# A change to a kernel

A Trainium2 kernel in raw Bass. Each change is traced through the code before it is run; then its result is given, and at the end why.

## The inputs

From the reference program:

~~~python
D_MODEL = 1024
BATCH = 1
SEQ = 1024
DEPTH = 2
DEC_BATCH = 8
DEC_SEQ = 1
PAST_LEN = 2048
PAGE_SIZE = 128
N_EVEN = (DEPTH + 1) // 2
N_ODD = DEPTH // 2
H_A = 4
DK_A = D_MODEL // 8
DV_A = D_MODEL // 8
CONV_A = 4
CHUNK_A = 64
H_B = 8
DH_B = D_MODEL // 16
Q_BLOCK = 128
FORGET_BIAS = 9.0
D_CONV = D_MODEL
CONV_C = 31
N_MEM = 256
H_X = 4
DH_X = D_MODEL // H_X
D_FF = 4 * D_MODEL
EPS = 1e-6
W_QK_A = H_A * DK_A
W_V_A = H_A * DV_A
W_B = H_B * DH_B
W_CONV_A = 2 * W_QK_A + W_V_A
OFF_ZA = W_CONV_A
OFF_AA = OFF_ZA + W_V_A
OFF_BA = OFF_AA + H_A
OFF_QB = OFF_BA + H_A
OFF_KB = OFF_QB + W_B
OFF_VB = OFF_KB + W_B
OFF_FB = OFF_VB + W_B
P_EVEN = OFF_FB + H_B
kernel_name = 'hybrid_gdn_fox_conformer_step'
F32 = jnp.float32
~~~

The reference program's inputs, by name, type and shape:

~~~text
x_prompt: float32 [1, 1024, 1024]
x_sample: float32 [8, 1, 1024]
mem_prompt: float32 [1, 256, 1024]
cache_fox_k: float32 [1, 160, 128, 8, 64]
cache_fox_v: float32 [1, 160, 128, 8, 64]
cache_fox_logf: float32 [1, 160, 128, 8]
page_table: int32 [8, 16]
state_gdn: float32 [1, 8, 4, 128, 128]
state_gdn_conv: float32 [1, 8, 3, 1536]
state_cfm_conv: float32 [1, 8, 30, 1024]
cache_mem_k: float32 [2, 8, 256, 4, 256]
cache_mem_v: float32 [2, 8, 256, 4, 256]
norm_mix: float32 [2, 1024]
w_in_e: float32 [1, 1024, 3600]
conv_a: float32 [1, 4, 1536]
a_log: float32 [1, 4]
dt_bias: float32 [1, 4]
gnorm_a: float32 [1, 128]
b_f: float32 [1, 8]
w_out_e: float32 [1, 1024, 1024]
w_pw1: float32 [1, 1024, 2048]
b_pw1: float32 [1, 2048]
w_dw: float32 [1, 31, 1024]
b_dw: float32 [1, 1024]
ln_g: float32 [1, 1024]
ln_b: float32 [1, 1024]
w_pw2: float32 [1, 1024, 1024]
norm_mem: float32 [2, 1024]
norm_x: float32 [2, 1024]
w_xq: float32 [2, 1024, 1024]
w_xkv: float32 [2, 1024, 2048]
w_xo: float32 [2, 1024, 1024]
norm_f: float32 [2, 1024]
w_up: float32 [2, 1024, 4096]
w_down: float32 [2, 4096, 1024]
norm_out: float32 [1024]
~~~

## The kernel

This version passes the check below. Parts that the changes do not touch are left out, as marked.

~~~python
from contextlib import ExitStack, contextmanager
import concourse.bass as bass
from concourse import mybir
P = 128
D = 1024
KC = D // P
SEQ, NB = 1024, 8
T = SEQ + NB
N3 = T // 3
QT = SEQ // P
PAST, PAGE = 2048, 128
NPG = PAST // PAGE
HA, HB, DHB = 4, 8, 64
# ... lines 14 to 18 left out
ARENA = 5 * KC * T + 2688 + 6144
# ... lines 20 to 55 left out
class Steps:
    def __init__(self, eng, sem):
        self.eng, self.sem, self.n, self.at = eng, sem, 0, None
    def link(self, ins):
        self.n += 1
        ins.then_inc(self.sem, 1)
        self.eng.wait_ge(self.sem, self.n if self.at is None else self.at + self.n)
    def lag(self, ins):
        self.n += 1
        ins.then_inc(self.sem, 1)
        self.eng.wait_ge(self.sem, self.n - 1 if self.at is None else self.at + (self.n - 1))
# ... lines 67 to 74 left out
def build(nc, xT_in, memT_in, vecs_in, x_spill, wall, wallb, wgate_in, st_gconv_in, st_cconv_in, pages_in, kpool, vpool, fpool, st_gdn,
          cmk, cmv, yT, fkT, fv, flf, gdn_p, gconv, gkeep, gdn_s, cconv, ckeep, mkT, mv):
    ctx = ExitStack()
    with ctx:
        def sb(name, shape, dt=F32):
            return ctx.enter_context(nc.sbuf_tensor(name, shape, dt))
        def sem(name):
            return ctx.enter_context(nc.semaphore(name))
# ... lines 83 to 85 left out
        XW = KC * T
        xT = at("xT", 0, [P, KC, T])
        aT = at("aT", XW, [P, KC, T])
        big = at("big", 2 * XW, [P, 12, T])
        hT = at("hT", 2 * XW + 12 * T, [P, KC, T])
        wk = at("wk", 3 * XW + 12 * T, [P, 8850])
# ... lines 92 to 94 left out
        h_hi = at("h_hi", ARENA - 6144 - 2 * XW, [P, KC, T], F32R)
        h_lo = at("h_lo", ARENA - 6144 - XW, [P, KC, T], F32R)
# ... lines 97 to 100 left out
        la = at("la", XW, [P, 2 * XW + 2688])
        vec = sb("vec", [P, NVEC])
        ident = sb("ident", [P, P])
        ones = sb("ones", [P, P])
        masks = sb("masks", [P, 14 * P])
        upper, later, strict, neg_qk, neg_ji, page_later, lev0T = (masks[:, n * P:(n + 1) * P] for n in range(7))
        lev = masks[:, 7 * P:].rearrange("p (s n) -> p s n", n=P)
        gt = sb("gt", [P, 9, 11, 4])
# ... lines 109 to 118 left out
        ps = ctx.enter_context(nc.psum_tensor("ps", [P, 8, 512], F32))
        def v(name, c=0, n=1):
            return vec[:, VOFF[name][0] + c:VOFF[name][0] + c + n]
        def part(buf, off, *shape):
            n = 1
            for s in shape:
                n *= s
            flat = buf[:, off:off + n]
            if len(shape) == 1:
                return flat
            names = "abcd"[:len(shape)]
            return flat.rearrange(f"p ({' '.join(names)}) -> p {' '.join(names)}",
                                  **{a: s for a, s in zip(names[1:], shape[1:])})
        bigf = big[:, :, :].rearrange("p a b -> p (a b)")
        hTf = hT[:, :, :].rearrange("p a b -> p (a b)")
        aTf = aT[:, :, :].rearrange("p a b -> p (a b)")
        psf = ps[:, :, :].rearrange("p a b -> p (a b)")
# ... lines 136 to 144 left out
        stored = sem("stored")
        act_steps, dve_steps, pool_steps = sem("act_steps"), sem("dve_steps"), sem("pool_steps")
        nm_sq, nm_add, nm_sum, nm_rt, nm_rc, nm_bc, nm_cp, nm_out, nm_t, nm_hi = (sem("nm_" + n) for n in (
            "sq", "add", "sum", "rt", "rc", "bc", "cp", "out", "t", "hi"))
        w_split = sem("w_split")
        n_stored = [0]
        S = {}
        def pool_consts(pool):
# ... lines 153 to 165 left out
            for s in range(7):
                b = 1 << s
                half = lev[:, s, :].rearrange("p (k t r) -> p k t r", t=2, r=b)[:, :, 0, :]
# ... lines 169 to 185 left out
            for n in range(2):
                for m in range(2):
                    link(g.affine_select(out=strips[:, n, :], in_=strips[:, n, :], compare_op=ALU.not_equal, fill=1.0,
                                         base=-32 * (2 * m + n), pattern=[[-1, 32]], channel_multiplier=1))
            link(g.memset(head_rows, 1.0))
            link(g.affine_select(out=head_rows[:, 0:1], in_=head_rows[:, 0:1], compare_op=ALU.is_ge, fill=0.0,
                                 base=P // 2 - 1, pattern=[[0, 1]], channel_multiplier=-1))
            link(g.affine_select(out=head_rows[:, 1:2], in_=head_rows[:, 1:2], compare_op=ALU.is_ge, fill=0.0,
                                 base=-P // 2, pattern=[[0, 1]], channel_multiplier=1))
# ... lines 195 to 247 left out
        sq, acc0, rbc0 = part(wk, 0, 2, T), part(wk, 2 * T, T), part(wk, 3 * T, T)
# ... lines 249 to 252 left out
        X_NORM, M_NORM, F_NORM = (2, 7), (1, 6), (3, 8)
        OUT0 = {n: 8 * n for n in range(10)}
        SPLIT = {2: 0, 3: 1, 4: 2, 5: 3, 7: 4, 8: 5}
        SPREAD_AT = {1: 3584, 6: 3584, 2: 2048, 7: 2048}
# ... lines 257 to 270 left out
        def pe_sums(pe, n, width):
            acc = bufs(n)[1]
            pe.wait_ge(nm_add, 8 * (n + 1))
            if n:
                pe.wait_ge(nm_cp, n)
# ... lines 276 to 279 left out
        def pe_spread(pe, n, width):
            base = SPREAD_AT.get(n, 0)
# ... lines 282 to 286 left out
        def act_norm(act, n, src, width, wait):
# ... lines 288 to 292 left out
        def act_square(act, n, src, width, c):
            if c >= 2:
                act.wait_ge(nm_add, 8 * n + c - 1)
            nc.scalar.activation(bufs(n)[0][:, c % 2, 0:width], src[:, c, :], ACT.Square).then_inc(nm_sq, 1)
# ... lines 297 to 301 left out
        def act_spread(act, n, width):
            base, rbc = SPREAD_AT.get(n, 0), bufs(n)[2]
# ... lines 304 to 308 left out
            ins.then_inc(nm_cp, 1)
# ... lines 310 to 312 left out
        def act_hi(act, n, c):
# ... lines 314 to 316 left out
            nc.scalar.activation(h_hi[:, c, :], tt[:, c % 2], ACT.Copy).then_inc(nm_hi, 1)
# ... lines 318 to 329 left out
        def dve_norm(dve, n, width, residual_of=None):
            sq, acc, rbc = bufs(n)
            if residual_of is None:
                for c in range(KC):
                    dve.wait_ge(nm_sq, 8 * n + c + 1)
                    if c == 0:
                        nc.vector.tensor_copy(acc[:, 0:width], sq[:, 0, 0:width]).then_inc(nm_add, 1)
# ... lines 337 to 340 left out
            else:
# ... lines 342 to 344 left out
                with dve.Fori(0, 2) as i:
                    for j in range(4):
# ... lines 347 to 351 left out
                        nc.vector.tensor_tensor(acc, acc, sq[:, j % 2], ALU.add).then_inc(nm_add, 1)
# ... lines 353 to 357 left out
        def dve_mixed_norms(dve, l, name):
            m, x, g0 = M_NORM[l], X_NORM[l], GROUP0[name]
            sqm_, accm_, _ = bufs(m)
            sq, acc, _ = bufs(x)
            S["dve"].link(nc.vector.memset(acc, 0.0))
            dve.wait_ge(psum_free, g0)
            for c in range(KC):
# ... lines 365 to 367 left out
                if c == 0:
                    for k in range(KC):
# ... lines 370 to 372 left out
                        else:
                            nc.vector.tensor_tensor(accm_, accm_, sqm_[:, k % 2], ALU.add).then_inc(nm_add, 1)
                        dve.wait_ge(nm_add, 8 * m + k + 1)
# ... lines 376 to 381 stand in the diff
                    dve_scale(dve, m, m_raw, m_n, NMEM, f"norm_mem{l}")
            dve_root(dve, x, T)
        def dve_scale(dve, n, src, dst, width, gain):
            rbc = bufs(n)[2]
            dve.wait_ge(nm_cp, n + 1)
            if n not in SPLIT:
                for c in range(KC):
                    nc.vector.scalar_tensor_tensor(out=dst[:, c, :], in0=src[:, c, :], scalar=v(gain, c), in1=rbc[:, 0:width],
# ... lines 390 to 403 left out
        def pe_product(pe, name, pairs, src, width, wait_src):
            wait_src(pe)
            p0, g0 = PAIR0[name], GROUP0[name]
            cols = [(n * N3, N3) for n in range(3)] if width == T else [(0, width)]
            with pe.Fori(0, pairs) as i:
                for s in range(2):
                    pe.wait_ge(w_loaded[s], i * 16 + 16 * (p0 + 1))
                    for o in range(2):
                        j = 2 * s + o
                        st = (g0 + j) % 2
                        pe.wait_ge(psum_free, i * 4 + (g0 + j - 1))
                        for k in range(KC):
                            for n, (c0, cn) in enumerate(cols):
# ... lines 417 to 431 stand in the diff
            with pe.Fori(0, rounds) as i:
                for j in range(4):
                    pe.wait_ge(w_split, i * 4 + (t0 + j + 3))
                    pe.wait_ge(psum_free, i * 4 + (g0 + j - 1))
                    product3_tile(pe, j, hi, lo, wait_src if j == 0 else None)
        def pe_product3_mem(pe, name, l, hi, lo, wait_src):
            t0, g0 = TILE0[name], GROUP0[name]
            for j in range(8):
                if j == 3:
                    pe_sums(pe, M_NORM[l], NMEM)
                elif j == 4:
# ... lines 443 to 449 stand in the diff
                for j in range(4):
                    eng.wait_ge(psum_ready, i * 4 + (g0 + j + 1))
                    op(i, j, (g0 + j) % 2).then_inc(psum_free, 1)
# ... lines 453 to 461 left out
        def store(pool, dst, src):
            n_stored[0] += 1
            pool.dma_start(dst, src).then_inc(stored, 16)
# ... lines 465 to 489 left out
        gates_ready, gates_u, gates_exp, gates_done = (sem(n) for n in (
# ... lines 491 to 493 left out
        G_G, G_GC, G_RQ, G_RK, G_RQE, G_RKB, G_B, G_BE, G_KD, G_EL, G_E = range(11)
# ... lines 495 to 519 left out
        def act_gate_sums(act):
            act.wait_ge(gates_u, 2)
            for src, dst in ((G_GC, G_E), (G_KD, G_KD), (G_EL, G_EL)):
                nc.scalar.activation(gt[:, :, dst, :], gt[:, :, src, :], ACT.Exp).then_inc(gates_exp, 1)
        def dve_gates(dve):
# ... lines 525 to 549 left out
            vv.tensor_tensor(gt[:, :, G_G, :], h[:, :, 0:4], coef, ALU.mult).then_inc(gates_done, 1)
# ... lines 551 to 559 left out
            vv.tensor_tensor(gt[:, :, G_KD, :], gt[:, :, G_EL, :], gt[:, :, G_GC, :], ALU.subtract).then_inc(gates_u, 1)
# ... lines 561 to 695 left out
        fs = {n: sem("fs_" + n) for n in fs_names}
        xTf = xT[:, :, :].rearrange("p a b -> p (a b)")
# ... lines 698 to 820 left out
        def act_fox_values(act, i):
            act.wait_ge(fs["free"], i * 8 + 42)
            nc.scalar.activation(s_out, ps[:, 6, :], ACT.Copy).then_inc(fs["pvc"], 1)
        def act_fox_turned(act, i):
# ... lines 825 to 829 left out
            ins.then_inc(fs["pvc"], 1)
        def dve_fox_rows(dve):
# ... lines 832 to 838 left out
            vv.tensor_reduce(s_tot, s_lft.rearrange("p (t h) -> p h t", h=HB), AX.X, ALU.add).then_inc(fs["lftot"], 1)
# ... lines 840 to 845 left out
        def dve_key_scores(dve, i, j, link):
            vv = nc.vector
            for s in range(2):
                q = 2 * (j % 2) + s
                dve.wait_ge(fs[f"ring{s}"], i * 256 + 64 * (j + 1))
                dve.wait_ge(fs["free"], i * 8 + (2 * j + s + 2))
                link(vv.tensor_tensor(s_prod.rearrange("p (g n) -> p g n", g=4), s_ring[:, s, :, :],
                                      s_qb[:, ds(i * 2 + j // 2, 1), :].to_broadcast([P, 4, 512]), ALU.mult))
                vv.tensor_reduce(s_sc[:, ds(i * 2 + j // 2, 1), 4 * q:4 * q + 4, :].rearrange("p a g h -> p (a g h)"),
                                 s_prod.rearrange("p (x n) -> p x n", n=DHB), AX.X, ALU.add).then_inc(fs["free"], 1)
        def dve_fox_soft(dve):
            link, vv = S["dve"].link, nc.vector
            dve.wait_ge(fs["free"], 34)
# ... lines 859 to 871 left out
            vv.tensor_reduce(s_sum, s_sc.rearrange("p b g h -> p b h g"), AX.X, ALU.add).then_inc(fs["by_dve"], 1)
# ... lines 873 to 879 left out
        def dve_fox_out(dve):
            link, vv = S["dve"].link, nc.vector
            dve.wait_ge(fs["pvc"], NB)
            for t in range(2):
                half = slice(64 * t, 64 * t + 64)
                link(vv.tensor_tensor(s_pv[half], s_v[half], heads_even_odd(s_sn, t)[half], ALU.mult))
                vv.tensor_tensor(aT[half, 4:8, SEQ:T], s_pv[half], s_o.rearrange("p b (c t) -> p t c b", t=2)[half, t],
                                 ALU.add).then_inc(fs["out"], 1)
        conv_done, conv_st, conv_pad, conv_silu = (sem("conv_" + n) for n in ("done", "st", "pad", "silu"))
# ... lines 889 to 891 left out
        def pool_conv(pool):
            pool.wait_ge(stored, 16 * 5)
# ... lines 894 to 896 left out
        def act_conv(act):
            g0 = GROUP0["conv"]
            act.wait_ge(conv_pad, 1)
            with act.Fori(0, 3) as i:
                for j in range(4):
                    st = (g0 + j) % 2
# ... lines 903 to 905 left out
                    nc.scalar.activation(thirds(c_raw[:, 3:T + 3]), psum_set(st), ACT.Copy).then_inc(psum_free, 1)
# ... lines 907 to 909 left out
        def dve_conv(dve):
            vv, g0, w0 = nc.vector, GROUP0["conv"], VOFF["conv_a"][0]
            dve.wait_ge(stored, 16 * 5)
            dve.wait_ge(conv_st, 16)
            dve.wait_ge(fs["qbc"], 2)
            dve.sem_inc(fs["free"], 2)
            with S["dve"].loop(3, 4 * 9) as i:
                link = S["dve"].link
                for j in range(4):
                    dve.wait_ge(psum_free, i * 4 + (g0 + j + 1))
                    chunk = big[:, ds(i * 4 + j, 1), :].rearrange("p a n -> p (a n)")
                    for t in range(CA):
# ... lines 922 to 927 left out
                        link(vv.scalar_tensor_tensor(out=chunk[:, SEQ:T], in0=row, scalar=tap, in1=chunk[:, SEQ:T],
                                                     op0=ALU.mult, op1=ALU.add))
                        ins = vv.scalar_tensor_tensor(out=chunk[:, 0:SEQ], in0=c_raw[:, t:t + SEQ], scalar=tap,
                                                      in1=chunk[:, 0:SEQ], op0=ALU.mult, op1=ALU.add)
# ... lines 932 to 934 left out
                    dve_key_scores(dve, i, j, link)
            for j in range(4):
# ... lines 937 to 943 stand in the diff
            for h in range(heads):
                if h >= 2:
                    act.wait_ge(l2_ps, n0 + h - 1)
                nc.scalar.activation(sq[:, h % 2, :], src[:, h, :], ACT.Square).then_inc(l2_sq, 1)
            act.wait_ge(l2_ps, n0 + heads)
            nc.scalar.activation(l_st[:, 0:9 * heads], ps[:, 6, 0:9 * heads], ACT.Sqrt, bias=eps[:, 0:1], scale=scale)\
                .then_inc(l2_rt, 1)
        def pe_squares(pe, n0, heads, sq):
            for h in range(heads):
                pe.wait_ge(l2_sq, n0 + h + 1)
                for t in range(9):
                    ins = nc.tensor.matmul(ps[:, 6, h * 9 + t:h * 9 + t + 1], sq[:, h % 2, tile_at[t]:tile_at[t] + P],
                                           ones[:, 0:1], start=True, stop=True)
                ins.then_inc(l2_ps, 1)
        def dve_norm_gates(dve):
# ... lines 959 to 965 left out
            vv.tensor_tensor(gt[:, :, G_RKB, :], gt[:, :, G_RK, :], gt[:, :, G_B, :], ALU.mult).then_inc(l2_rt, 1)
        gd = {n: sem("gd_" + n) for n in ("bc", "pre", "ex", "p", "lt", "ac", "kb", "b1", "b", "ed", "x", "xc", "e", "u", "uc",
                                          "ws", "vn", "su", "o", "oc", "s", "fill", "l")}
        Q8 = 2 * HA * P
        ROUNDS = QT // 2
# ... lines 971 to 973 left out
        kn, kb, qn, qg, vn, ktok, vb, kbg = (quad(hTf, n) for n in range(8))
# ... lines 975 to 981 left out
        KN, QN, KB, QG, CUM = range(5)
# ... lines 983 to 1008 left out
        def half(ap, s, t):
# ... lines 1010 to 1018 left out
        def pool_gdn(pool):
# ... lines 1020 to 1024 left out
            def refill():
                g.tensor_copy(E_, over8(ident[:, :]))
                g.tensor_copy(D_, over8(ident[:, :])).then_inc(gd["fill"], 1)
            refill()
            for r in range(ROUNDS):
# ... lines 1030 to 1033 left out
                g.tensor_tensor(split(kbg), split(ktok), per_token(G_BE, r), ALU.mult).then_inc(gd["kb"], 1)
                g.tensor_tensor(split(kd), split(ktok), per_token(G_KD, r), ALU.mult).then_inc(gd["kb"], 1)
                for s in range(2, 7):
# ... lines 1037 to 1042 left out
                    if s == 3:
                        pool.wait_ge(gd["ac"], 3 * r + 3)
                        g.tensor_tensor(split(vb), split(vtok), per_token(G_B, r), ALU.mult).then_inc(gd["kb"], 1)
# ... lines 1046 to 1049 left out
        def pe_gdn(pe):
# ... lines 1051 to 1055 left out
            def spread(group):
                if group is None:
                    return
                kind, r, a = group
# ... lines 1060 to 1063 left out
                for h in range(HA):
                    ins = mm(to[:, h, :], cc(KIND[kind], r, 4 * a + h).to_broadcast([P, P]),
                             (upper if kind == CUM else ident)[:, :], start=True, stop=True)
                ins.then_inc(gd["bc"], 1)
# ... lines 1068 to 1073 stand in the diff
                    pe.wait_ge(gd["uc"], 2 * r)
                each(lambda x: mm(P01[:, x, :], kn[:, x, :], kb[:, x, :], start=True, stop=True), "p")
                if r:
                    pe.wait_ge(gd["oc"], 2 * r)
                each(lambda x: nc.tensor.transpose(P45[:, x, :], kn[:, x, :], ident[:]), "p")
# ... lines 1079 to 1085 left out
                if r:
                    pe.wait_ge(fs["pvc"], 2 * r)
# ... lines 1088 to 1115 left out
                for a in range(2):
# ... lines 1117 to 1119 left out
                    if a:
                        pe.wait_ge(gd["oc"], 2 * r + 1)
                    for x in hs:
                        mm(bank4(5)[:, x % 4, :], S_[:, x % 4, :], qg[:, x, :], start=(x == hs[0]), stop=False)
                    pe.wait_ge(gd["vn"], 2 * r + a + 1)
                    each(lambda x: mm(bank4(2)[:, x % 4, :], kd[:, x, :], vn[:, x, :], start=True, stop=True), "su", hs)
                    each(lambda x: mm(bank4(5)[:, x % 4, :], vn[:, x, :], AT[:, x, :], start=False, stop=(x == hs[-1])), "o", hs)
        def act_gdn(act):
# ... lines 1128 to 1139 left out
            for r in range(ROUNDS):
                act.wait_ge(gd["p"], 5 * r + 2)
                if r:
                    act.wait_ge(gd["e"], 11 * r)
                    act.wait_ge(gd["kb"], 3 * r)
                    act.wait_ge(gd["vn"], 2 * r)
# ... lines 1146 to 1155 left out
                for s in range(1, 7):
                    act.wait_ge(gd["x"], 6 * r + s)
                    copy(half(X_, s, 1), bank_half(0, s)).then_inc(gd["xc"], 1)
# ... lines 1159 to 1169 left out
                for a in range(2):
                    act.wait_ge(gd["o"], 2 * r + a + 1)
                    copy(big[:, 8:12, tokens(r, a)], bank4(5)).then_inc(gd["oc"], 1)
        def dve_gdn(dve):
            vv = nc.vector
            link = S["dve"].link
            def take(group):
                if group is None:
                    return
                kind, r, a = group
                n = N_GROUP[group]
                bank = bank4(1 + 2 * (n % 3))
                dve.wait_ge(gd["bc"], n + 1)
                if kind == CUM:
                    for h in range(HA):
                        ins = vv.scalar_tensor_tensor(out=DT[:, 4 * a + h, :], in0=bank[:, h, :], scalar=cc(G_GC, r, 4 * a + h),
                                                      in1=neg_ji[:], op0=ALU.subtract, op1=ALU.add)
                else:
                    to, lo = {KN: (kn, 4), QN: (qn, 0), KB: (kb, 4), QG: (qg, 0)}[kind]
                    ins = vv.tensor_tensor(to[:, 4 * a:4 * a + 4, :], big[:, lo:lo + 4, tokens(r, a)], bank, ALU.mult)
                ins.then_inc(gd["pre"], 1)
            dve.wait_ge(l2_rt, 2)
# ... lines 1192 to 1197 stand in the diff
                vv.tensor_tensor(LT, P01, DT, ALU.mult).then_inc(gd["lt"], 1)
                dve.wait_ge(gd["lt"], 2 * r + 1)
                dve.wait_ge(gd["fill"], r + 1)
# ... lines 1201 to 1204 left out
                vv.tensor_tensor(odd(E_), odd(over8(ident[:, :])), tmp, ALU.subtract).then_inc(gd["ed"], 1)
# ... lines 1206 to 1215 left out
                vv.tensor_tensor(even(D_), even(over8(ident[:, :])), tmp, ALU.subtract).then_inc(gd["ed"], 1)
                for s in range(1, 7):
# ... lines 1218 to 1220 left out
                    vv.tensor_tensor(half(E_, s, 1), half(E_, s, 1), bank_half(2, s), ALU.subtract).then_inc(gd["ed"], 1)
                    if s < 6:
                        dve.wait_ge(gd["e"], 11 * r + 2 * s)
                        vv.tensor_tensor(half(D_, s, 0), half(D_, s, 0), bank_half(4, s), ALU.subtract).then_inc(gd["ed"], 1)
                    take(behind_d(r)[s - 1])
                for a in range(2):
                    dve.wait_ge(gd["ws"], 2 * r + a + 1)
                    dve.wait_ge(gd["uc"], 2 * r + 2)
                    vv.tensor_tensor(vn[:, 4 * a:4 * a + 4, :], u_[:, 4 * a:4 * a + 4, :], bank4(4), ALU.subtract)\
                        .then_inc(gd["vn"], 1)
                    dve.wait_ge(gd["su"], 2 * r + a + 1)
                    dve.wait_ge(gd["s"], 2 * r + a + 1)
                    for h in range(HA):
# ... lines 1234 to 1335 stand in the diff
                at_chunk(xT, i * 4 + j), at_chunk(xT, i * 4 + j), psum_set(st), ALU.add))
        q32 = la[:, 0:XW].rearrange("p (c t) -> p c t", c=KC)
        m_raw, m_n = part(la, 0, KC, NMEM), part(la, 2048, KC, NMEM)
        m_k, m_v = part(la, XW, KC, NMEM), part(la, XW + 2048, 2, D)
        x_ring = part(la, 12352, 2, 2, D)
        xa = {n: sem("xa_" + n) for n in ("mem", "q", "qs", "s", "m", "e", "p", "t", "tc", "o", "oc", "col",
                                          "qb", "qbc", "oh", "free", "by_dve", "by_pe", "ex", "pv",
                                          "pvc", "ring0", "ring1", "vr0", "vr1")}
        x_q = part(la, 2 * XW, 2, KC, P)
        x_p = part(la, 12352, 2, HX, NMEM)
        x_t = part(la, 14400, 2, KC, P)
        x_st = part(la, 18576, 2, 3, HX)
        k_ring, r_prod, r_qb = part(xTf, 0, 2, 2, D), part(xTf, 4 * D, 2, D), part(xTf, 6 * D, 2, D)
        r_pad = part(la, 2 * XW, NB, 2, NB * HX)
        r_out = part(la, 2 * XW + 512, 512)
# ... lines 1351 to 1364 stand in the diff
        V_SEMS = ("ring0", "ring1", "vr0", "vr1")
        def pe_memory(pe, l):
            t0, g0 = TILE0[f"mk{l}"], GROUP0[f"mk{l}"]
# ... lines 1368 to 1373 stand in the diff
                pe.wait_ge(w_loaded[j], 16 * (NPAIRS + (t0 + t) // 2 + 1))
                pe.wait_ge(psum_free, g0 + t - 1)
                if t < 8:
# ... lines 1377 to 1387 left out
            pool.dma_start(m_raw, memT_in).then_inc(xa["mem"], 16)
        def pool_cross(pool, l):
            if l == 0:
# ... lines 1391 to 1396 stand in the diff
            store(pool, mv[l].rearrange("(t p) n -> p t n", p=P), m_v)
            pool.wait_ge(nm_out, OUT0[X_NORM[l]] + 8)
            store(pool, x_spill, xT[:])
            split_tiles(pool, f"xq{l}")
            xo = TILE0[f"xo{l}"]
            pool_split(pool, xo, xo + 2)
            pool.wait_ge(stored, 16 * n_stored[0])
# ... lines 1404 to 1411 left out
            with pool.Fori(0, 3) as r:
                for e in range(2):
                    pool.wait_ge(xa["s"], r * 2 + (8 * l + e + 1))
                    nc.gpsimd.tensor_copy(x_q[:, e], q32[:, :, ds(r * 256 + (2 + e) * P, P)]).then_inc(xa["qs"], 1)
                    pool.wait_ge(xa["free"], r * 2 + (8 * l + e + 1))
                    key_row(ds(r * 2 + (2 + e), 1), e)
            for b in range(NB):
                if b < 2:
                    pool.wait_ge(xa["free"], 8 * l + 7 + b)
                elif b < 4:
                    pool.wait_ge(xa["oc"], 8 * l + 10)
# ... lines 1423 to 1430 left out
        def pe_cross(pe, l):
# ... lines 1432 to 1457 left out
            def values(r, e):
                pe.wait_ge(xa["tc"], r * 2 + (8 * l + e + 2))
                pe.wait_ge(xa["oc"], r * 2 + (8 * l + e + 2))
# ... lines 1461 to 1483 left out
            pe.wait_ge(xa["oc"], 8 * l + 10)
            pe.wait_ge(xa["q"], 8 * l + 9)
            pe.wait_ge(xa["by_dve"], 5 * l + 1)
            nc.tensor.transpose(ps[0:32, 2, 0:P], r_mx.rearrange("p b h -> p (b h)"), ident[:]).then_inc(xa["by_pe"], 1)
# ... lines 1488 to 1491 left out
            mm(ps[:, 2, 128:160], ones[:], r_sum.rearrange("p b h -> p (b h)"), start=True, stop=True).then_inc(xa["by_pe"], 1)
# ... lines 1493 to 1501 left out
            pe.wait_ge(xa["pvc"], 2 * l + 1)
# ... lines 1503 to 1506 left out
            pe.wait_ge(xa["pvc"], 2 * l + 2)
# ... lines 1508 to 1560 left out
        def dve_cross(dve, l):
# ... lines 1562 to 1571 left out
            def rest(r, e):
                cols = slice(None), slice(None), ds(r * 256 + e * P, P)
# ... lines 1574 to 1582 left out
                dve.sem_inc(xa["free"], 1)
# ... lines 1584 to 1650 left out
        def by_chunk(sem_, base):
            return lambda pe, k: pe.wait_ge(sem_, base + k + 1)
# ... lines 1653 to 1701 left out
        def act_conv_out(act):
            for n in range(8):
                c, half = 4 + n // 2, n % 2
# ... lines 1705 to 1747 left out
        def dve_conformer(dve):
# ... lines 1749 to 1764 left out
            dve.wait_ge(cm["st"], 16)
# ... lines 1766 to 1781 left out
            with S["dve"].loop(2, 2 * 36) as i:
                lag = S["dve"].lag
# ... lines 1784 to 1799 left out
                dve.sem_inc(cm["out"], 2)
            lag = S["dve"].lag
            dve.wait_ge(cm["glu"], 10)
            for c in (4, 6):
# ... lines 1804 to 1809 left out
                dve.sem_inc(cm["out"], 2)
# ... lines 1811 to 1833 left out
        def act_mean(act):
# ... lines 1835 to 1837 left out
            nc.scalar.activation(rbc1, psf[:, 0:T], ACT.Copy).then_inc(cm["by_act"], 1)
# ... lines 1839 to 1862 left out
        def _(pool):
# ... lines 1864 to 1870 left out
            store(pool, flf[SEQ:T, :], lf[P - NB:P, QT, :])
# ... lines 1872 to 1874 left out
            pool.wait_ge(conv_silu, 12)
            store(pool, gkeep, st_gconv_in.rearrange("p c j b -> p c (j b)")[:, :, NB:])
            store(pool, ckeep.rearrange("p c (b j) -> p c b j", b=NB), st_cconv_in[:, :, :, 1:])
# ... lines 1878 to 1890 stand in the diff
            pool_gates(pool)
            pool.wait_ge(cm["out"], 8)
            store(pool, cconv, d_tail)
# ... lines 1894 to 1896 left out
            pool.wait_ge(stored, 16 * n_stored[0])
# ... lines 1898 to 1901 left out
            pool.wait_ge(stored, 16 * n_stored[0])
        @block.scalar
        def _(act):
# ... lines 1905 to 1918 left out
            act_conv(act)
            epilogue(act, "z", 1, lambda i, j, st: nc.scalar.activation(at_chunk(aT, i * 4 + j), psum_set(st), ACT.Silu))
            act_squares(act, big, 8, 1.0, qk_sq, qk_st)
# ... lines 1922 to 1933 stand in the diff
                act_norm(act, F_NORM[l], xT, T, behind(f"xo{l}"))
                act_scale(act, F_NORM[l])
                for g in range(FF_GROUPS):
# ... lines 1937 to 1950 left out
        def _(dve):
# ... lines 1952 to 1958 left out
            dve_conv(dve)
            dve_fox_soft(dve)
# ... lines 1961 to 1969 stand in the diff
                dve_mixed_norms(dve, l, ("out", "pw2")[l])
                dve_scale(dve, X_NORM[l], xT, None, T, f"norm_x{l}")
# ... lines 1972 to 1991 left out
        def _(pe):
# ... lines 1993 to 2003 left out
            pe_squares(pe, 0, 8, qk_sq)
            pe_fox_soft(pe)
# ... lines 2006 to 2012 stand in the diff
                pe_product3(pe, f"xq{l}", 2, h_hi, h_lo, by_chunk(nm_out, OUT0[X_NORM[l]]))
                pe_cross(pe, l)
                pe_product3(pe, f"xo{l}", 2, h_hi, h_lo, at_once((xa["oc"], 8 * l + 10), (xa["pvc"], 2 * l + 2)))
# ... lines 2016 to 2027 left out
def kernel(**inputs):
# ... lines 2029 to 2032 left out
    def cols(x, c):
# ... lines 2034 to 2087 left out
    args = {k: nc.dram_tensor(k, x.shape, mybir.dt.from_np(x.dtype), kind="ExternalInput").ap() for k, x in arrays.items()}
    args.update({k: nc.dram_tensor(k, s, F32, kind="ExternalOutput").ap() for k, s in outs.items()})
    args["x_spill"] = nc.dram_tensor("x_spill", (P, KC, T), F32, kind="Internal").ap()
# ... lines 2091 to 2105 left out
~~~

## The check

Each version is built for the chip and then run in the instruction-level simulator with its race detector on. The run must end, and the outputs must be finite and agree with the reference within bounds. A version can fail by a data race, a semaphore race, a deadlock, NaN or inf, wrong values, a read of memory that it has not written, or a refusal by the build. The simulator fills memory that was never written with NaN and refuses most reads of bytes that still belong to an earlier tile.

## Change 1, to the kernel above

~~~diff
--- before.py
+++ after.py
@@ -376,6 +376,8 @@
                 dve.wait_ge(nm_sq, 8 * x + c + 1)
                 dve.wait_ge(nm_add, 8 * x + c)
                 nc.vector.tensor_tensor(acc, acc, sq[:, c % 2], ALU.add).then_inc(nm_add, 1)
+                if l == 0 and c >= 4:
+                    dve_row_states(dve, c - 4)
                 if c == 1:
                     dve_root(dve, m, NMEM)
                 elif c == 2:
@@ -417,15 +419,15 @@
                                 ins = nc.tensor.matmul(ps[:, 3 * st + n, 0:cn], w[:, s, k, o * P:(o + 1) * P],
                                                        src[:, k, c0:c0 + cn], start=(k == 0), stop=(k == KC - 1))
                         ins.then_inc(psum_ready, 1)
-        def product3_tile(pe, j, hi, lo, wait_src=None):
-            for k in range(KC):
+        def product3_tile(pe, j, hi, lo, wait_src=None, chunks=range(KC)):
+            for k in chunks:
                 if wait_src is not None:
                     wait_src(pe, k)
                 for n_pass, (wt, src) in enumerate(((w_hi, hi), (w_hi, lo), (w_lo, hi))):
                     for n in range(3):
                         ins = nc.tensor.matmul(ps[:, 3 * (j % 2) + n, 0:N3], wt[:, j % 2, k, :],
-                                               src[:, k, n * N3:(n + 1) * N3], start=(k == 0 and n_pass == 0),
-                                               stop=(k == KC - 1 and n_pass == 2))
+                                               src[:, k, n * N3:(n + 1) * N3], start=(k == chunks[0] and n_pass == 0),
+                                               stop=(k == chunks[-1] and n_pass == 2))
             ins.then_inc(psum_ready, 1)
         def pe_product3(pe, name, rounds, hi, lo, wait_src):
             t0, g0 = TILE0[name], GROUP0[name]
@@ -443,7 +445,11 @@
                     pe_spread(pe, M_NORM[l], NMEM)
                 pe.wait_ge(w_split, t0 + j + 3)
                 pe.wait_ge(psum_free, g0 + j - 1)
-                product3_tile(pe, j, hi, lo, wait_src if j == 0 else None)
+                if name == "out" and j == 1:
+                    pe.wait_ge(gn["u"], HA + 1)
+                product3_tile(pe, j, hi, lo, wait_src if j == 0 else None, CAT if name == "out" else range(KC))
+                if name == "out" and j >= 4:
+                    pe_row_values(pe, j - 4)
         def epilogue(eng, name, pairs, op):
             g0 = GROUP0[name]
             with eng.Fori(0, pairs) as i:
@@ -937,7 +943,8 @@
                 dve_key_scores(dve, 3, j, S["dve"].link)
         l2_sq, l2_ps, l2_rt = sem("l2_sq"), sem("l2_ps"), sem("l2_rt")
         l2_n = [0]
-        l_st, l_rc = part(wk, 2100, 72), part(wk, 2180, 72)
+        gtf = gt[:, :, :, :].rearrange("p t k h -> p (t k h)")
+        l_st, l_rc = part(gtf, 96, 72), part(gtf, 168, 72)
         qk_sq, qk_st, qk_rc = part(hTf, 0, 2, T), part(wk, 7440, 72), part(wk, 7520, 72)
         def act_squares(act, src, heads, scale, sq, l_st):
             n0 = l2_n[0]
@@ -1068,6 +1075,7 @@
             pe.wait_ge(l2_rt, 2)
             for group in spread_of(0):
                 spread(group)
+            pe_row_factors(pe)
             for r in range(ROUNDS):
                 pe.wait_ge(gd["pre"], 8 if r == 0 else all_spread(r - 1))
                 if r:
@@ -1192,6 +1200,7 @@
             vv.memset(S_, 0.0).then_inc(gd["s"], 1)
             for group in spread_of(0):
                 take(group)
+            dve_row_factors(dve)
             for r in range(ROUNDS):
                 dve.wait_ge(gd["p"], 5 * r + 1)
                 dve.wait_ge(gd["ex"], 2 * r + 2)
@@ -1234,102 +1243,138 @@
                         ins = vv.scalar_tensor_tensor(out=S_[:, h, :], in0=S_[:, h, :], scalar=cc(G_EL, r, 4 * a + h),
                                                       in1=bank4(2)[:, h, :], op0=ALU.mult, op1=ALU.add)
                     ins.then_inc(gd["s"], 1)
-        gs = {n: sem("gs_" + n) for n in ("st", "cb", "n", "ps", "vn", "vr", "out")}
+        gs = {n: sem("gs_" + n) for n in ("st", "cb", "ps", "vn", "vr", "out")}
         NS = HA * NB
-        st = part(hTf, 0, NB, HA, P)
-        g_cb = part(wk, 4400, 6, HA, NB)
-        g_q, g_k, g_vb, g_qk, g_vn = (part(wk, 4600 + 32 * n, HA, NB) for n in range(5))
-        g_pair = part(wk, 4800, HA, NB, 2)
-        KINDS = (G_RQ, G_RK, G_RQE, G_BE, G_B, G_EL)
+        st_in = part(xTf, 0, NB, HA, P)
+        st_q = [part(la, 5120 + 1024 * q, 8, P) for q in range(3)] + [part(masks, 0, 8, P)]
+        g_rows = part(wk, 2048, 11 * HA, NB)
+        g_cb = part(wk, 7932, 11, HA, NB)
+        g_q, g_k, g_vb, g_qk, g_vn = (part(wk, 8284 + 32 * n, HA, NB) for n in range(5))
+        g_pair = part(wk, 8444, HA, NB, 2)
+        r_k, r_el, r_vn = (part(gtf, 32 * n, HA, NB) for n in range(3))
         def pool_gdn_rows(pool):
+            pool.wait_ge(fs["free"], 66)
+            pool.dma_start(st_in.rearrange("p b h n -> p (b h) n"), st_gdn.rearrange("b h p n -> p (b h) n"))\
+                .then_inc(gs["st"], 16)
             pool.wait_ge(gd["s"], QT + 1)
             store(pool, gdn_p, S_)
-            pool.dma_start(st.rearrange("p b h n -> p (b h) n"), st_gdn.rearrange("b h p n -> p (b h) n"))\
-                .then_inc(gs["st"], 16)
+            pool.wait_ge(gs["vn"], 2)
             pool.wait_ge(fs["out"], 2)
             pool.dma_start(xT[:], xT_in).then_inc(fs["back"], 16)
+        def pool_row_states(pool):
+            for q in range(4):
+                pool.dma_start(st_q[q], st_gdn[2 * q:2 * q + 2].rearrange("b h p n -> p (b h) n")).then_inc(gs["st"], 16)
+        kept = {}
+        def pool_keep_states(pool):
+            pool.wait_ge(gs["out"], 4)
+            for q in range(4):
+                store(pool, gdn_s[:, 8 * q:8 * q + 8], st_q[q])
+            kept["states"] = 16 * n_stored[0]
+        def pe_row_factors(pe):
+            pe.wait_ge(gs["cb"], 1)
+            nc.tensor.matmul(ps[:, 7, 0:352], ones[:], g_rows.rearrange("p k b -> p (k b)"), start=True, stop=True)\
+                .then_inc(gs["ps"], 1)
         def pe_gdn_rows(pe):
-            pe.wait_ge(gd["oc"], QT)
-            for n, kind in enumerate(KINDS):
-                for h in range(HA):
-                    ins = nc.tensor.matmul(ps[:, 7, (n * HA + h) * NB:(n * HA + h + 1) * NB],
-                                           gt[:, QT, kind, h:h + 1].to_broadcast([P, P]), ident[:, P - NB:P],
-                                           start=True, stop=True)
-            ins.then_inc(gs["cb"], 1)
             pe.wait_ge(gs["st"], 16)
-            pe.wait_ge(gs["n"], 1)
+            pe.wait_ge(gs["cb"], 2)
+            pe.wait_ge(fs["pvc"], 2 * ROUNDS)
             for h in range(HA):
                 for b in range(NB):
-                    nc.tensor.matmul(ps[:, 6, 2 * (h * NB + b):2 * (h * NB + b) + 2], st[:, b, h, :], g_pair[:, h, b, :],
+                    nc.tensor.matmul(ps[:, 6, 2 * (h * NB + b):2 * (h * NB + b) + 2], st_in[:, b, h, :], g_pair[:, h, b, :],
                                      start=True, stop=True)
             nc.tensor.matmul(ps[:, 7, 256:288], ones[:], g_qk.rearrange("p h b -> p (h b)"), start=True, stop=True)\
                 .then_inc(gs["ps"], 1)
-            pe.wait_ge(gs["vn"], 1)
-            for h in range(HA):
-                for b in range(NB):
-                    x = b * HA + h
-                    ins = nc.tensor.matmul(psf[:, x * P:x * P + P], g_vn[:, h, b:b + 1].to_broadcast([P, P]), ident[:],
-                                           start=True, stop=True)
+        def pe_row_values(pe, q):
+            pe.wait_ge(gs["vn"], 2)
+            pe.wait_ge(nm_cp, M_NORM[0] + 1)
+            if q:
+                pe.wait_ge(gs["out"], q)
+            for n in range(8):
+                b, h = 2 * q + n // HA, n % HA
+                ins = nc.tensor.matmul(psf[:, 3072 + n * P:3072 + (n + 1) * P], r_vn[:, h, b:b + 1].to_broadcast([P, P]),
+                                       ident[:], start=True, stop=True)
             ins.then_inc(gs["vr"], 1)
+        def dve_row_factors(dve):
+            link, vv = S["dve"].link, nc.vector
+            vv.tensor_tensor(g_rows, gt[:, QT, :, :].rearrange("p k (h b) -> p (k h) b", b=1).to_broadcast([P, 11 * HA, NB]),
+                             ident[:, P - NB:P].rearrange("p (a b) -> p a b", a=1).to_broadcast([P, 11 * HA, NB]), ALU.mult)\
+                .then_inc(gs["cb"], 1)
+            dve.wait_ge(gs["ps"], 1)
+            link(vv.tensor_copy(g_cb.rearrange("p k h b -> p (k h b)"), ps[:, 7, 0:352]))
+            cols = big[:, :, SEQ:T]
+            link(vv.tensor_tensor(g_q, cols[:, 0:4], g_cb[:, G_RQ], ALU.mult))
+            link(vv.tensor_tensor(g_k, cols[:, 4:8], g_cb[:, G_RK], ALU.mult))
+            link(vv.tensor_tensor(g_pair[:, :, :, 1], cols[:, 0:4], g_cb[:, G_RQE], ALU.mult))
+            link(vv.tensor_tensor(g_pair[:, :, :, 0], g_k, g_cb[:, G_BE], ALU.mult))
+            link(vv.tensor_tensor(g_vb, cols[:, 8:12], g_cb[:, G_B], ALU.mult))
+            vv.tensor_tensor(g_qk, g_q, g_k, ALU.mult).then_inc(gs["cb"], 1)
         def dve_gdn_rows(dve):
             link, vv = S["dve"].link, nc.vector
-            dve.wait_ge(gs["cb"], 1)
-            link(vv.tensor_copy(g_cb, ps[:, 7, 0:192].rearrange("p (n h b) -> p n h b", n=6, b=NB)))
+            dve.wait_ge(gs["ps"], 2)
             cols = big[:, :, SEQ:T]
-            link(vv.tensor_tensor(g_q, cols[:, 0:4], g_cb[:, 0], ALU.mult))
-            link(vv.tensor_tensor(g_k, cols[:, 4:8], g_cb[:, 1], ALU.mult))
-            link(vv.tensor_tensor(g_pair[:, :, :, 1], cols[:, 0:4], g_cb[:, 2], ALU.mult))
-            link(vv.tensor_tensor(g_pair[:, :, :, 0], g_k, g_cb[:, 3], ALU.mult))
-            link(vv.tensor_tensor(g_vb, cols[:, 8:12], g_cb[:, 4], ALU.mult))
-            vv.tensor_tensor(g_qk, g_q, g_k, ALU.mult).then_inc(gs["n"], 1)
-            dve.wait_ge(gs["ps"], 1)
             pr = ps[:, 6, 0:2 * NS].rearrange("p (h b t) -> p h b t", b=NB, t=2)
             qk = ps[:, 7, 256:288].rearrange("p (h b) -> p h b", b=NB)
             link(vv.tensor_tensor(g_vn, g_vb, pr[:, :, :, 0], ALU.subtract))
             link(vv.tensor_tensor(g_qk, qk, g_vn, ALU.mult))
             vv.tensor_tensor(cols[:, 8:12], g_qk, pr[:, :, :, 1], ALU.add).then_inc(gs["vn"], 1)
-            dve.wait_ge(gs["vr"], 1)
-            def decay(x):
-                b, h = divmod(x, HA)
-                return vv.tensor_scalar(st[:, b, h, :], st[:, b, h, :], g_cb[:, 5, h, b:b + 1], None, ALU.mult)
-            def update(x):
-                b, h = divmod(x, HA)
-                return vv.scalar_tensor_tensor(out=st[:, b, h, :], in0=psf[:, x * P:x * P + P], scalar=g_k[:, h, b:b + 1],
-                                               in1=st[:, b, h, :], op0=ALU.mult, op1=ALU.add)
+            vv.tensor_copy(r_k, g_k)
+            vv.tensor_copy(r_el, g_cb[:, G_EL])
+            vv.tensor_copy(r_vn, g_vn).then_inc(gs["vn"], 1)
+        def dve_row_states(dve, q):
+            vv = nc.vector
+            if q == 0:
+                dve.wait_ge(gs["st"], 80)
+                dve.wait_ge(gs["vn"], 2)
+            dve.wait_ge(gs["vr"], q + 1)
             lag = S["dve"].lag
+            def decay(n):
+                b, h = 2 * q + n // HA, n % HA
+                return vv.tensor_scalar(st_q[q][:, n, :], st_q[q][:, n, :], r_el[:, h, b:b + 1], None, ALU.mult)
+            def update(n):
+                b, h = 2 * q + n // HA, n % HA
+                return vv.scalar_tensor_tensor(out=st_q[q][:, n, :], in0=psf[:, 3072 + n * P:3072 + (n + 1) * P],
+                                               scalar=r_k[:, h, b:b + 1], in1=st_q[q][:, n, :], op0=ALU.mult, op1=ALU.add)
             lag(decay(0))
-            for x in range(1, NS):
-                lag(decay(x))
-                lag(update(x - 1))
-            link(update(NS - 1))
+            for n in range(1, 8):
+                lag(decay(n))
+                lag(update(n - 1))
+            S["dve"].link(update(7))
             dve.sem_inc(gs["out"], 1)
         gn = {n: sem("gn_" + n) for n in ("rc", "bc", "u")}
-        n_t = part(wk, 2300, 2, T)
+        n_t = part(bigf, 6160, 2, T)
+        o_sq = part(bigf, 4096, 2, T)
+        n_s = part(bigf, 8224, HA, NB)
         def pe_head_norm(pe):
-            pe.wait_ge(gs["out"], 1)
-            pe_squares(pe, 8, HA, sq)
+            pe.wait_ge(gs["vn"], 1)
+            pe.wait_ge(gd["oc"], QT)
+            pe_squares(pe, 8, HA, o_sq)
             pe.wait_ge(gn["rc"], 1)
             for h in range(HA):
+                nc.tensor.matmul(ps[:, 5, h * NB:(h + 1) * NB], l_rc[:, h * 9 + QT:h * 9 + QT + 1].to_broadcast([P, P]),
+                                 ident[:, P - NB:P], start=True, stop=True)
+            for h in range(HA):
                 if h >= 2:
-                    pe.wait_ge(gn["u"], h - 1)
-                base = 1536 * (h % 2)
-                for t in range(9):
-                    cnt = P if t < QT else NB
-                    ins = nc.tensor.matmul(psf[:, base + t * P:base + t * P + cnt],
-                                           l_rc[:, h * 9 + t:h * 9 + t + 1].to_broadcast([P, P]), ident[:, P - cnt:P],
+                    pe.wait_ge(gn["u"], h)
+                base = (1536, 3072)[h % 2]
+                for t in range(QT):
+                    ins = nc.tensor.matmul(psf[:, base + t * P:base + (t + 1) * P],
+                                           l_rc[:, h * 9 + t:h * 9 + t + 1].to_broadcast([P, P]), ident[:],
                                            start=True, stop=True)
                 ins.then_inc(gn["bc"], 1)
         def dve_head_norm(dve):
             link, vv = S["dve"].link, nc.vector
             dve.wait_ge(l2_rt, 3)
             vv.reciprocal(l_rc[:, 0:36], l_st[:, 0:36]).then_inc(gn["rc"], 1)
+            dve.wait_ge(gn["bc"], 1)
+            link(vv.scalar_tensor_tensor(out=n_s, in0=big[:, 8:12, SEQ:T], scalar=v("gnorm"),
+                                         in1=ps[:, 5, 0:NS].rearrange("p (h b) -> p h b", b=NB), op0=ALU.mult, op1=ALU.mult))
+            vv.tensor_tensor(aT[:, 0:HA, SEQ:T], aT[:, 0:HA, SEQ:T], n_s, ALU.mult).then_inc(gn["u"], 1)
             for h in range(HA):
                 dve.wait_ge(gn["bc"], h + 1)
-                if h >= 2:
-                    dve.wait_ge(gn["u"], h - 1)
-                link(vv.scalar_tensor_tensor(out=n_t[:, h % 2], in0=big[:, 8 + h, :], scalar=v("gnorm"),
-                                             in1=psf[:, 1536 * (h % 2):1536 * (h % 2) + T], op0=ALU.mult, op1=ALU.mult))
-                vv.tensor_tensor(aT[:, h, :], aT[:, h, :], n_t[:, h % 2], ALU.mult).then_inc(gn["u"], 1)
+                base = (1536, 3072)[h % 2]
+                link(vv.scalar_tensor_tensor(out=n_t[:, h % 2, 0:SEQ], in0=big[:, 8 + h, 0:SEQ], scalar=v("gnorm"),
+                                             in1=psf[:, base:base + SEQ], op0=ALU.mult, op1=ALU.mult))
+                vv.tensor_tensor(aT[:, h, 0:SEQ], aT[:, h, 0:SEQ], n_t[:, h % 2, 0:SEQ], ALU.mult).then_inc(gn["u"], 1)
         def residual(dve, name, pairs):
             dve.wait_ge(psum_free, GROUP0[name])
             epilogue(dve, name, pairs, lambda i, j, st: nc.vector.tensor_tensor(
@@ -1351,14 +1396,20 @@
         r_sc = part(la, 18624, NB, 2, HX)
         r_mx, r_mb, r_sum, r_rs = (part(la, 18720 + 32 * n, NB, HX) for n in range(4))
         r_mc, r_col = part(la, 18860, 1), part(la, 18870, 2, KC)
-        cat_hi, cat_lo, mix_free = sem("cat_hi"), sem("cat_lo"), sem("mix_free")
-        def act_cat(act):
-            act.wait_ge(mix_free, 1)
-            for c in range(KC):
+        cat_hi, cat_lo = sem("cat_hi"), sem("cat_lo")
+        CAT = [4, 5, 6, 7, 0, 1, 2, 3]
+        def act_cat(act, half):
+            if half == 0:
+                act.wait_ge(fs["out"], 2)
+                act.wait_ge(gd["oc"], QT)
+            else:
+                act.wait_ge(gn["u"], HA + 1)
+            for c in CAT[4 * half:4 * half + 4]:
                 nc.scalar.activation(h_hi[:, c, :], aT[:, c, :], ACT.Copy).then_inc(cat_hi, 1)
-        def dve_cat(dve):
-            for c in range(KC):
-                dve.wait_ge(cat_hi, c + 1)
+        def dve_cat(dve, half):
+            for n in range(4 * half, 4 * half + 4):
+                c = CAT[n]
+                dve.wait_ge(cat_hi, n + 1)
                 nc.vector.tensor_tensor(h_lo[:, c, :], aT[:, c, :], h_hi[:, c, :].bitcast(F32), ALU.subtract)\
                     .then_inc(cat_lo, 1)
         v_slots = [k_ring[:, 0], k_ring[:, 1], x_ring[:, 0], x_ring[:, 1]]
@@ -1368,6 +1419,8 @@
             for t in range(16):
                 j = t % 2
                 if t == 2:
+                    if l == 0:
+                        pe.wait_ge(gs["out"], 4)
                     pe_sums(pe, X_NORM[l], T)
                 elif t == 4:
                     pe_spread(pe, X_NORM[l], T)
@@ -1391,6 +1444,8 @@
                 pool_memory(pool)
                 pool_split(pool, 2, TILE0["out"] + 8)
             pool_hand_back(pool, f"mk{l}")
+            if l == 0:
+                pool_keep_states(pool)
             pool_hand_back(pool, f"mv{l}")
             pool.wait_ge(*freed(f"mv{l}", 2))
             store(pool, mkT[l].rearrange("(c p) m -> p c m", p=P), m_k)
@@ -1878,13 +1933,10 @@
             store(pool, gconv, c_tail)
             pool_gdn(pool)
             pool_gdn_rows(pool)
-            pool.wait_ge(gs["out"], 1)
-            store(pool, gdn_s, st.rearrange("p b h n -> p (b h) n"))
-            pool.wait_ge(gn["u"], 4)
             pool.wait_ge(stored, 16 * n_stored[0])
-            pool.sem_inc(mix_free, 1)
             pool_split(pool, 0, 2)
             pool.wait_ge(cat_lo, 8)
+            pool_row_states(pool)
             pool_cross(pool, 0)
             pool_split(pool, TILE0["pw1"], TILE0["pw1"] + 2)
             pool_conformer(pool)
@@ -1922,12 +1974,15 @@
             act_fox_soft(act)
             act_gdn(act)
             l2_n[0] = 8
+            act_cat(act, 0)
             act.wait_ge(gs["vn"], 1)
-            act_squares(act, big[:, 8:12, :], HA, 1.0 / P, sq, l_st)
-            act_cat(act)
+            act_squares(act, big[:, 8:12, :], HA, 1.0 / P, o_sq, l_st)
+            act_cat(act, 1)
             def cross(l):
                 act_mixed_norms(act, l, ("out", "pw2")[l])
                 act_memory(act, l)
+                if l == 0:
+                    act.wait_ge(stored, kept["states"])
                 epilogue(act, f"xq{l}", 2, copy_to(q32, float(DHX) ** -0.5))
                 act_cross(act, l)
             def mlp(l):
@@ -1961,9 +2016,10 @@
             dve_norm_gates(dve)
             dve_gdn(dve)
             dve_fox_out(dve)
+            dve_cat(dve, 0)
             dve_gdn_rows(dve)
             dve_head_norm(dve)
-            dve_cat(dve)
+            dve_cat(dve, 1)
             def cross(l):
                 if l == 0:
                     dve.wait_ge(fs["back"], 16)
@@ -2006,7 +2062,7 @@
             pe_gdn(pe)
             pe_gdn_rows(pe)
             pe_head_norm(pe)
-            pe_product3_mem(pe, "out", 0, h_hi, h_lo, by_chunk(cat_lo, 0))
+            pe_product3_mem(pe, "out", 0, h_hi, h_lo, lambda pe, k: pe.wait_ge(cat_lo, CAT.index(k) + 1))
             def cross(l):
                 pe.wait_ge(nm_out, OUT0[M_NORM[l]] + 8)
                 pe_memory(pe, l)
~~~

### Trace

1. Hunks in order.
 - Mixed norms: `dve_row_states` for l=0, c=4..7.
 - `product3_tile`: chunk order becomes a parameter.
 - `pe_product3_mem`: wait `gn["u"]` 5, order `CAT`, `pe_row_values` after tiles 4..7.
 - `l_st`, `l_rc` move from `wk` to `gt`.
 - `pe_row_factors` and `dve_row_factors` run before the GDN rounds, using bank 7.
 - State rows: `st_in` in xT, `st_q` in `la` and `masks`, small rows in `wk` 7932 up. Semaphores `gs` st, cb, ps, vn, vr, out.
 - Head norm: scratch in `big`; banks 3, 4, 5, 6, 7.
 - `mix_free` goes; `act_cat` and `dve_cat` split in halves.
 - `pe_memory`: wait `gs["out"]` 4 at t=2.
 - Pool: `pool_keep_states` between the two hand-backs. ACT: wait `stored` at `kept["states"]` before `xq0`.

2. Layout in fp32 words: XW=8256. xT 0..8256, aT 8256..16512, big 16512..28896, hT 28896..37152, wk 37152..46002. `h_hi` is 27456..35712, `h_lo` 35712..43968, `la` 8256..27456. `h_hi` chunks 4..7 cover hTf 2688..6816, and chunk 0 starts inside big chunk 10. `h_lo` chunks 4..7 cover wk 2688..6816. That explains `CAT`: half 0 touches no part of big, and half 1 waits `gn["u"], HA + 1`, when big 8..11 are consumed.

3. Do row scratch and `h_lo` collide? `g_cb` ends at 8284, the five rows at 8444, `g_pair` at 8508, below 8850; all lie above wk 6816. `o_sq` is bigf 4096..6160, `n_t` 6160..8224, `n_s` 8224..8256, inside big chunks 3..7. Their last reads (DVE `take`, row factors) precede `gs["vn"]` 1, which ACT waits for. No overlap.

4. wk 6816..8850 also lies in the arena's last 6144 words, whose use is left out. If weight splits live there, Pool's waits `gs["vn"], 2` and full `stored` precede `pool_split(pool, 0, 2)`. The later state update reads only `r_k`, `r_el`, `r_vn` in gt 0..96, and the norm uses gt 96..240. These are disjoint and written before their reads. S_'s address is left out.

5. Row factors: the product with ident columns 120..127, summed by a ones matmul, gives gt[120+b]. The output is 352 columns, 1408 bytes, one bank. `g_cb` is indexed by kind, matching `G_RQ` and the others. All eleven kinds are printed as written or read elsewhere for all tiles. PE waits cb 1, DVE waits ps 1, and PE's write of 256:288 waits cb 2, after the copy. What else uses bank 7 in round 0, or wk 2048..2400, is in left-out lines.

6. `st_in`: Pool waits free 66. Counting: 2 + 32 key steps = 34, and the value side waits i*8+42, which is 66 at i=3. PE waits st 16, cb 2 and pvc 8 before writing bank 6. The xT reload waits vn 2, after PE's read of `st_in`. Ordered.

7. Head norm semaphores: u is 1 after the rows, 2 after h=0, 5 after h=3. PE for h=2 waits u 2, for h=3 u 3. Does dropping the DVE wait on `n_t` reuse break anything? bc 3 is issued only after PE saw u 2, which is h=0's multiply complete. It closes. Bank 6 squares are read by ACT before `gn["rc"]`, and base 3072 is written only for h=1. Bank 5 is read after bc 1. Tile 1 of `out`, on banks 3..5, waits u 5.

8. Row states: tile 4, then values(0), to which DVE at c=4 answers with out 1. Tile 5 needs psum_free g0+4, given by c=3; values(1) needs out 1. At the last trip values(3) needs out 3, from c=6. No cycle. Banks 6 and 7 are past `nm_cp` 2, and X sums at t=2 wait out 4. DVE waits st 80 = 16 + 4*16, a full count. `st_q` in la 5120..8192 is old aT, free after cat_lo 8; m_raw and m_n end at la 4096. `masks` readers in the printed GDN code are finished by then. The mixed-norm buffers' addresses are left out.

9. State stores: Pool waits out 4, issues four `store` calls on `stored`, and records `kept["states"] = 16 * n_stored[0]`. Call the earlier total 16N, already waited for in full before the split; ACT then waits for 16(N+4) before the `xq0` epilogue writes q32, la 0..8256, which covers three of the four `st_q` buffers. Pool's body stands first in source, so the key is set before ACT uses it.

10. Can other increments meet that wait? After keep, Pool does `pool_hand_back(pool, f"mv{l}")`, `pool.wait_ge(*freed(f"mv{l}", 2))`, then `store(pool, mkT[l]...)` and `store(pool, mv[l]...)`, all on `stored`. Nothing printed between makes Pool wait for the four state stores; `freed` names product progress. ACT reaches its wait after `act_memory`, with nothing holding mkT's store back until ACT has passed.

11. So the four state DMAs and the mkT DMA may be in flight on one semaphore. The Trainium skill's DMA page states that engines finish independently and that with two DMAs in flight on one semaphore an early completion of the later can fill the count before the earlier has landed. Fifteen of sixteen increments of a state store plus one of mkT also reach 16(N+4). Same-queue placement does not order completion, by that page. ACT could then overwrite `st_q` while it is read.

12. Is this covered by the older use of `stored`? `dve_conv` waits 16*5, and Pool waits 16*5 too, with its next printed stores behind `conv_silu` 12, which depends on that DVE work. Pool's other printed waits use the full total. The ACT wait is the only printed partial count with later stores allowed in flight.

13. Weighing. The split products, head norm and row updates close on their waits. The standing fault is ACT's wait on `kept["states"]`: the mkT store's increments can satisfy it. With typical timing the state stores land well before mv's products end, so values would likely stay right, and the failure would come from the detector as a semaphore race. Should it take same-queue DMAs as ordered, the version would pass. The forecast is a semaphore race, with notable doubt.

Verdict before the run: it fails with a semaphore race (chance of passing: 45 in 100).

### Result

The version failed with a semaphore race.

~~~text
SemaphoreRace: Pool (I-908) increments semaphore 106:stored from 208 to 224 and is not ordered after Activation (I-2176)'s wait for it >= 208, which can be met by Pool (I-892) (incremented it to 160), Pool (I-893) (incremented it to 176), Pool (I-894) (incremented it to 192), Pool (I-895) (incremented it to 208) and also by Pool (I-893) (incremented it to 176), Pool (I-894) (incremented it to 192), Pool (I-895) (incremented it to 208) and this update: on hardware the wait may pass after either.
~~~

## Trying a fix

Steps 10 and 11 found it: I-892 to I-895 are the four state stores reaching 208, and I-908, likely mkT's store, lifts `stored` to 224 unordered against ACT's wait. Pool must wait for `kept["states"]` before that store, leaving the second hand-back free.

~~~diff
--- before.py
+++ after.py
@@ -1449,4 +1449,6 @@
             pool_hand_back(pool, f"mv{l}")
             pool.wait_ge(*freed(f"mv{l}", 2))
+            if l == 0:
+                pool.wait_ge(stored, kept["states"])
             store(pool, mkT[l].rearrange("(c p) m -> p c m", p=P), m_k)
             store(pool, mv[l].rearrange("(t p) n -> p t n", p=P), m_v)
~~~

Every later increment of `stored` now follows Pool's full count of 208, so it is ordered after the increments ACT's wait counts. The state stores need nothing from Pool after issue, so the added wait cannot close a cycle; no count or space changes. The remaining risk is a second fault in left-out lines, such as buffer addresses near `st_q` or bank 7, that this race hid. Chance of passing: 72 in 100.

The patched version passed the check.

The pass confirms that holding Pool before the mkT store closes the race; no chip ran it. The patch cures the fault, since later increments on `stored` now follow the four that ACT counts. It gives up the overlap of the state stores with the mkT store and, through Pool's order, with mv's. A semaphore for the state stores alone would likely keep that overlap. That I-908 is mkT's store remains likely, as left-out lines bear on it.

## Why change 1 failed

The deciding rule: an increment that a wait does not count is safe when it is ordered after the wait or after the increments that the wait counts, and the mkT store's had neither. Before the change, ACT had no printed wait on `stored`, and `gdn_s` was stored earlier from `hTf`.

A chip could be harmed too (not run): an early pass lets the `xq0` epilogue write `q32` over three `st_q` buffers still being read.

The trace in hindsight. Steps 9 to 11 decided it, and they hold. Two clauses are false, though neither bears on the forecast. Step 7 says that base 3072 is written only for h=1, but `(1536, 3072)[h % 2]` gives it to h=3 as well; both writes come after `gn["rc"]`, so the conclusion stands. Step 5 says that all eleven kinds are printed for all tiles, but `G_RQ` and `G_RQE` are printed only as read for tile `QT`, in the old `KINDS` loop; the row factors use only that tile. Step 10's reading of `freed` and the hand-back as product progress rested on left-out lines; the message bears out that nothing there orders the pair. Steps 4, 5 and 8 left addresses and bank uses open. The patched version keeps those lines and passes, which settles them for this check only. Step 13's doubt, whether same-queue stores would count as ordered, is settled: the detector did not take the later store's increment as ordered after the state stores' increments.

To carry over. Where a wait takes a partial total of a semaphore shared by several DMAs, check that every increment that the wait does not count is ordered after the wait or after the increments that it counts; otherwise a later DMA's increments can stand in for an earlier one's.
